# A change to a kernel

A Trainium2 kernel in Tile. Each change is traced through the code before it is run; then its result is given, and at the end why.

## The inputs

From the reference program:

~~~python
D_MODEL = 1024
BATCH = 1
SEQ = 512
DEPTH = 1
HEAD_DIM = 64
DSA_HEADS = 8
DIFF_HEADS = 4
DIFF_DIM = 64
IDX_HEADS = 8
IDX_DIM = 64
TOPK_MAX = 256
D_FF = 4 * D_MODEL
ROPE_THETA = 10000.0
EPS = 1e-6
Q_BLOCK = 128
NEG = -1e30
DSA_W = DSA_HEADS * HEAD_DIM
DIFF_W = DIFF_HEADS * 2 * DIFF_DIM
MIX_W = DSA_W + DIFF_W
IN_SIZES = (DSA_W, DSA_W, DSA_W,
            IDX_HEADS * IDX_DIM, IDX_DIM, IDX_HEADS,
            DIFF_W, DIFF_W, DIFF_W)
IN_COLS = int(sum(IN_SIZES))
SPLIT_POINTS = tuple(int(v) for v in np.cumsum(IN_SIZES)[:-1])
f32 = jnp.float32
N_HEADS_ATTN = 8
N_KV_HEADS = 2
HEAD_DIM_ATTN = 64
ATTN_GROUP = N_HEADS_ATTN // N_KV_HEADS
WINDOW = 128
ATTN_BLOCK = WINDOW
N_REL_BUCKETS = 32
REL_MAX_DISTANCE = 128
N_HEADS_MLSTM = 4
HEAD_DIM_MLSTM = 128
MLSTM_CHUNK = 64
CONV_WIDTH = 5
ATTN_Q_W = N_HEADS_ATTN * HEAD_DIM_ATTN
ATTN_KV_W = N_KV_HEADS * HEAD_DIM_ATTN
MLSTM_W = N_HEADS_MLSTM * HEAD_DIM_MLSTM
MLSTM_GATE_W = 2 * 2 * N_HEADS_MLSTM
def setup_inputs(seed=0):
    out = dict(first_inputs(seed))
    for name, value in second_inputs(seed + 1).items():
        if name != "x":
            out[name + "_2"] = value
    return out
def setup_inputs(seed=0):
    import zlib
    import numpy as np
    out = dict(_drawn_inputs(seed))
    spreads = {}
    factors = {'g_post_mix': 2.721,
     'g_pre_mlp': 2.857,
     'g_post_mlp': 2.903,
     'lambda_q1': 8.0,
     'norm1_g_2': 8.0,
     'attn_q_gain_2': 8.0,
     'attn_k_gain_2': 8.0,
     'attn_sink_2': 8.0,
     'rel_bias_table_2': 2.926,
     'mlstm_conv_b_2': 64.0,
     'mlstm_out_gain_2': 8.0,
     'merge_b_2': 8.0,
     'norm2_g_2': 4.714,
     'b_router_group_2': 5.27,
     'b_router_expert_2': 7.163}
    for name, (base, spread) in spreads.items():
        noise = np.random.default_rng([zlib.crc32(name.encode()), seed]).standard_normal(out[name].shape)
        drawn = base * np.exp(spread * noise) if base else spread * noise
        out[name] = __import__('jax').numpy.asarray(drawn.astype(out[name].dtype))
    for name, factor in factors.items():
        out[name] = (out[name] * factor).astype(out[name].dtype)
    return out
~~~

## The kernel

This version passes the check below. Parts that the changes do not touch are left out, as marked.

~~~python
import math
from contextlib import ExitStack
import numpy as np
import concourse.bass as bass
import concourse.tile as tile
from concourse import mybir
F32 = mybir.dt.float32
F32R = mybir.dt.float32r
BF16 = mybir.dt.bfloat16
I32 = mybir.dt.int32
U32 = mybir.dt.uint32
AF = mybir.ActivationFunctionType
ALU = mybir.AluOpType
AX = mybir.AxisListType
PSUM = bass.MemoryType.PSUM
DRAM = bass.MemoryType.DRAM
P = 128
S = 512
NT = S // P
D = 1024
KD = D // P
# ... lines 22 to 76 left out
def tile_kernel(tc, I, out, dbg=None, stop=None):
# ... lines 78 to 80 left out
    const = root.enter_context(tc.tile_pool(name="const", bufs=1))
    small = root.enter_context(tc.tile_pool(name="small", bufs=4))
    wpool = tc.alloc_tile_pool(name="wpool", bufs=1)
    apool = tc.alloc_tile_pool(name="apool", bufs=1)
    hpool = tc.alloc_tile_pool(name="hpool", bufs=1, side="right")
    PS = {"pool": None, "lay": None}
    ident = const.tile([P, 128], F32, name="ident")
# ... lines 88 to 93 left out
    def uid():
        ctr[0] += 1
        return ctr[0]
    def psum_layout(**lay):
# ... lines 98 to 100 left out
        if lay:
            PS["pool"] = tc.alloc_tile_pool(name=f"ps{uid()}", bufs=1, space=PSUM, reuse_waits="tile")
# ... lines 103 to 106 left out
        nc.tensor.matmul(ps, ah, bh, start=first, stop=False)
        nc.tensor.matmul(ps, ah, bl, start=False, stop=False)
        nc.tensor.matmul(ps, al, bh, start=False, stop=last)
    def split(hi, lo, src, scale=None, lo_eng=nc.vector):
        if scale is None:
            nc.scalar.activation(hi, src, AF.Copy)
            return lo_eng.tensor_tensor(lo, src, hi.bitcast(F32), op=ALU.subtract)
        nc.scalar.activation(hi, src, AF.Copy, scale=scale)
        return nc.vector.scalar_tensor_tensor(lo, src, scale, hi.bitcast(F32), op0=ALU.mult, op1=ALU.subtract)
    WK = 2
    NRAW, NWS = 3, 12
    wload, lo_engine = [None], [nc.vector]
# ... lines 119 to 126 left out
        pool, tag, bufs = to
# ... lines 128 to 135 left out
    def lin_tok(A, w2d, cols, evac, KT=KD, r0=0, W=None):
        n = sum(c[1] for c in cols)
        W = W or weights(w2d, r0, KT, cols)
# ... lines 139 to 149 left out
    def lin_T(A, w2d, cols, evac, KT=KD, halves=None, W=None):
        nf = sum(c[1] for c in cols) // P
        W = W or weights(w2d, 0, KT, cols)
        def blk(ps, f, c0, c1, ks=range(KT)):
# ... lines 154 to 160 left out
        if halves:
            pss = [bank(tag) for tag in halves]
# ... lines 163 to 187 left out
    def run(*gens):
        for g in gens:
            for _ in g:
                pass
# ... lines 192 to 210 left out
    def transpose4(src, nblk=4):
        ps = bank("t")
# ... lines 213 to 229 left out
    def norm_to_A(xt, grow, t):
# ... lines 231 to 235 left out
        ss = small.tile([P, 1], F32, tag="ss", name=f"ss{uid()}")
        nc.vector.tensor_tensor(ss, s2[:, 0:1], s2[:, 1:2], op=ALU.add)
        rs = rstd(ss, 1, 1.0 / D)
        for c in range(2):
            cl = slice(c * 512, (c + 1) * 512)
# ... lines 241 to 260 left out
    hp = nrm.enter_context(tc.tile_pool(name="nrm1", bufs=1))
    gv = hpool.tile([P, D], F32, tag="h", bufs=2, name="gv")[0:KD, 0:P]
# ... lines 263 to 267 left out
    for t in range(NT):
        xt.append(hp.tile([P, D], F32, name=f"xt{t}"))
# ... lines 270 to 276 left out
    for t in range(NT):
        for half in range(2):
            ps = transpose4(xt[t][:, half * 512:(half + 1) * 512])
            for j in range(4):
                k = half * 4 + j
                split(Ah[:, k, t * P:(t + 1) * P], Al[:, k, t * P:(t + 1) * P], ps[:, j * P:(j + 1) * P],
                      scale=gx[:, k:k + 1])
    for t in range(NT):
        h = hpool.tile([P, D], F32, tag="h", bufs=2, name=f"h{uid()}")
        ss = small.tile([P, 1], F32, tag="ss", name=f"ss{uid()}")
# ... lines 287 to 293 left out
    ap1 = att.enter_context(tc.tile_pool(name="att1", bufs=1, reuse_waits="tile"))
# ... lines 295 to 324 left out
    apA = spa.enter_context(tc.tile_pool(name="sparse", bufs=1, reuse_waits="tile"))
# ... lines 326 to 335 left out
        nc.vector.tensor_tensor(dst, t1, t2, op=ALU.add)
# ... lines 337 to 342 left out
    def ev_idx0(t, ps):
# ... lines 344 to 349 left out
        def post():
            tp = transpose4(r[:, 256:384], 1)
            cl = slice(t * P, (t + 1) * P)
# ... lines 353 to 358 left out
    def ev_rope(dst):
        def ev(t, ps):
            r = a2("r")
            rope(r.rearrange("p (h d) -> p h d", d=64), ps, t, 8)
            def post():
                tp = transpose4(r)
# ... lines 365 to 398 left out
    def softmax_scores(q, k, b, mask, scale, accum=None):
        n = (b + 1) * P
        ps = bank("s")
# ... lines 402 to 410 left out
        ps = transpose4(p, b + 1)
# ... lines 412 to 414 left out
    def pipeline(items, *stages):
        st = {}
        for i in range(len(items) + len(stages) - 1):
# ... lines 418 to 420 left out
            yield
    mt = {}
    oaT = big(apA, "oaT")
    def a_qk(it, _):
# ... lines 425 to 431 left out
    def a_pv(it, pT):
# ... lines 433 to 436 left out
        for kb in range(b + 1):
            nc.tensor.matmul(o_ps[:, h % 4, :], pT[:, kb * P:(kb + 1) * P], va[:, kb, h, :],
                             start=kb == 0, stop=kb == b)
        if h % 4 == 3:
            rc = small.tile([P, 4], F32, tag="rc4", name=f"rca{uid()}")
# ... lines 442 to 446 left out
        if h == 7:
            ps = transpose4(mt["a"])
            nc.scalar.activation(oaT[:, :, b * P:(b + 1) * P], ps.rearrange("p (j t) -> p j t", t=P), AF.Copy)
# ... lines 450 to 452 left out
    def d_qk(it, _):
# ... lines 454 to 456 left out
        acc = small.tile([P, 2], F32, tag="acc", bufs=8, name=f"acc{uid()}")
        p = [softmax_scores(qdT[o:o + 64, h, b * P:(b + 1) * P], kdT[o:o + 64, h, :n], b, mask, 0.125,
                            acc[:, k:k + 1]) for k, o in enumerate((0, 64))]
        rc = small.tile([P, 2], F32, tag="rc", bufs=8, name=f"rc{uid()}")
        nc.vector.reciprocal(rc, acc)
        nc.vector.tensor_scalar(rc[:, 1:2], rc[:, 1:2], nlam, None, op0=ALU.mult)
        nc.scalar.activation(p[1][:, :n], p[1][:, :n], AF.Copy, scale=rc[:, 1:2])
        nc.vector.scalar_tensor_tensor(p[0][:, :n], p[0][:, :n], rc[:, 0:1], p[1][:, :n], op0=ALU.mult, op1=ALU.add)
        return p[0]
    def d_pv(it, pT):
# ... lines 467 to 470 left out
        for kb in range(b + 1):
# ... lines 472 to 475 left out
        ss = small.tile([P, 4], F32, tag="ss4", name=f"ssd{b}")
        m = a2("mt")
        for h in range(4):
            nc.scalar.activation(m[:, h * P:(h + 1) * P], o_ps[:, h * P:(h + 1) * P], AF.Square,
                                 accum_out=ss[:, h:h + 1])
        rs = rstd(ss, 4, 1.0 / 128)
# ... lines 482 to 484 left out
        ps = transpose4(m)
        split(mixh[:, 4:8, b * P:(b + 1) * P], mixl[:, 4:8, b * P:(b + 1) * P],
              ps.rearrange("p (j t) -> p j t", t=P))
        blocks[0] += 1
    y = yq.tile([P, NT, D], F32, tag="y", name="y")
    w_out = I["w_out"][0]
    w_up = I["w_up"][0]
    def out_a(c):
        return lin_tok(A, w_out, [(c * 512, 512)],
                       lambda t, ps: nc.scalar.activation(y[:, t, c * 512:(c + 1) * 512], ps, AF.Copy), KT=4)
    bh = lambda nh: [(b, h) for b in range(NT) for h in range(nh)]
    run(lin_tok(A, w_in, cols_i, ev_idx0, W=per_row(us)), lin_tok(A, w_in, [(O_QI + 256, 256)], ev_idx1),
        lin_tok(A, w_in, [(O_QA, 512)], ev_rope(qaT)))
    weave((chain(lin_tok(A, w_in, [(O_KA, 512)], ev_rope(kaT)),
                 lin_tok(A, w_in, [(O_VA, 512)], lambda t, ps: nc.scalar.activation(
                     va[:, t, :, 0:64], ps.rearrange("p (h d) -> p h d", d=64), AF.Copy, scale=rx[:, t:t + 1]))), 16),
          (chain(scores(), best(1)), 40))
    weave((chain(lin_tok(A, w_in, [(O_VD, 512)], lambda t, ps: nc.scalar.activation(
                     vd[:, t, :], ps, AF.Copy, scale=rx[:, t:t + 1])),
# ... lines 504 to 507 left out
    for c in range(4):
        split(mixh[:, c, :], mixl[:, c, :], oaT[:, c, :])
    spa.close()
    xp = tc.alloc_tile_pool(name="xp", bufs=1, side="right", reuse_waits="tile")
    x1 = xp.tile([P, NT, D], F32, name="x1")
    for t in range(NT):
        nc.sync.dma_start(x1[:, t, :], x_in[t * P:(t + 1) * P, :])
    nrm = ExitStack()
    hp = nrm.enter_context(tc.tile_pool(name="nrm2", bufs=1, side="right", reuse_waits="tile"))
    g_post = load_row(hp, I["g_post_mix"], D, bufs=1)
    g_pre2 = load_row(hp, I["g_pre_mlp"], D, tag="grow2", bufs=1)
    def add_normed(t, y0, y1, st, g, gn):
        ss = small.tile([P, 1], F32, tag="ss", name=f"ss{uid()}")
        nc.vector.tensor_tensor(ss, st[:, 0, t:t + 1], st[:, 1, t:t + 1], op=ALU.add)
        rs = rstd(ss, 1, 1.0 / D)
        for c, (src, dst) in enumerate((y0, y1)):
            cl = slice(c * 512, (c + 1) * 512)
            nc.vector.scalar_tensor_tensor(dst, src, rs, g[:, cl], op0=ALU.mult, op1=ALU.mult)
            eng = nc.vector if c else nc.gpsimd
            eng.tensor_tensor(x1[:, t, cl], x1[:, t, cl], dst, op=ALU.add)
        norm_to_A(x1[:, t, :], gn, t)
    up0 = []
    def out_d():
        st = small.tile([P, 2, NT], F32, tag="st", bufs=2, name="st_mix")
        W = [per_row([wunit(w_out, 512 + u * WK * P, [(c * 512, 512)], *([(hp, "wx", 4)] if c else []))
# ... lines 533 to 536 left out
        for t in range(NT):
            while blocks[0] <= t:
                yield
            for c in range(2):
                ps = bank("mm")
                for k in range(4):
                    mm3(ps, mixh[:, 4 + k, t * P:(t + 1) * P], mixl[:, 4 + k, t * P:(t + 1) * P],
                        W[c][k][0], W[c][k][1], k == 0, k == 3)
# ... lines 545 to 548 left out
                yield
# ... lines 550 to 565 left out
    yq.release()
    mlp = ExitStack()
    up = mlp.enter_context(tc.tile_pool(name="mlp", bufs=1, reuse_waits="tile"))
    hp = up
    uT = up.tile([P, DFF // P, S], F32, name="uT")
    y = up.tile([P, NT, 512], F32, name="y2")
    def ev_up(c):
        def ev(f, ps):
            u = uT[:, c * 4 + f, :]
            nc.scalar.activation(u, ps, AF.Relu)
            nc.vector.tensor_tensor(u, u, u, op=ALU.mult)
        return ev
    dram = root.enter_context(tc.tile_pool(name="dram", bufs=1, space=DRAM))
    y_d = dram.tile([2 * S, D], F32, name="y_d")
    def clear_y(pool):
        zero = pool.tile([P, D], F32, name=f"zero{uid()}")
        nc.gpsimd.memset(zero, 0.0)
        for t in range(NT):
# ... lines 584 to 592 stand in the diff
            psum_layout(mm=5, t=3)
        else:
            run(lin_T(A, w_up, [(c * 512, 512)], ev_up(c)))
    g_post = load_row(up, I["g_post_mlp"], D, bufs=1)
    g_pre2 = load_row(up, I["norm1_g_2"], D, tag="grow2", bufs=1)
    def split_u(s, t0, t1):
        k = s % 2 * 4
        split(Ah[:, k:k + 4, t0:t1], Al[:, k:k + 4, t0:t1], uT[:, s * 4:s * 4 + 4, t0:t1])
    def lin_down(c, evac):
        cols = [(c * 512, 512)]
        ns = DFF // 512
        pss = [bank("mm") for _ in range(NT)]
        def step(t, s, W):
            for k in range(4):
                j = s % 2 * 4 + k
                mm3(pss[t], Ah[:, j, t * P:(t + 1) * P], Al[:, j, t * P:(t + 1) * P], W[k][0], W[k][1],
                    s == 0 and k == 0, s == ns - 1 and k == 3)
        for s in range(ns - 2):
            W = weights(w_down, s * 512, 4, cols)
# ... lines 612 to 616 left out
            for t in range(NT):
                step(t, s, W)
        W = weights(w_down, (ns - 2) * 512, 8, cols)
        split_u(ns - 2, 0, S)
        split_u(ns - 1, 0, S)
        for t in range(NT):
            step(t, ns - 2, W[0:4])
            tick()
            step(t, ns - 1, W[4:8])
            tick()
            evac(t, pss[t])
    st = small.tile([P, 2, NT], F32, tag="st", bufs=2, name="st_mlp")
    def ev0(t, ps):
        j = up.tile([P, 512], F32, tag="y1t", bufs=2, name=f"jk{uid()}")
        nc.scalar.activation(j, ps, AF.Square, accum_out=st[:, 0, t:t + 1])
        nc.vector.tensor_copy(y[:, t, :], ps)
    def ev1(t, ps):
        y1 = up.tile([P, 512], F32, tag="y1t", bufs=2, name=f"y1t{uid()}")
        nc.scalar.activation(y1, ps, AF.Square, accum_out=st[:, 1, t:t + 1])
# ... lines 636 to 638 left out
    dump("x1", x1)
    x1_d = dram.tile([S, D], F32, name="x1_d")
    for t in range(NT):
        nc.sync.dma_start(x1_d[t * P:(t + 1) * P, :], x1[:, t, :])
# ... lines 643 to 658 left out
    tp2 = att.enter_context(tc.tile_pool(name="tmp2", bufs=1, reuse_waits="tile"))
    ap2 = att.enter_context(tc.tile_pool(name="att2", bufs=1, reuse_waits="tile"))
    def a2(nm):
        return tp2.tile([P, 512], F32, tag="a2", bufs=7, name=f"{nm}{uid()}")
    gq = tc.alloc_tile_pool(name="gq", bufs=1, side="right", reuse_waits="tile")
# ... lines 664 to 669 left out
    for i, nm in enumerate(("attn_q_gain_2", "attn_k_gain_2")):
        for k in range(2):
            nc.sync.dma_start(vrow[64 + i:65 + i, k * 64:(k + 1) * 64], I[nm])
    ps = bank("t")
    nc.tensor.transpose(ps[:, 0:74], vrow, ident[0:74, 0:74])
# ... lines 675 to 687 left out
    ps = bank("t")
# ... lines 689 to 703 left out
    gv = gq.tile([P, NT, 2, 65], F32, name="gv")
    nc.gpsimd.memset(gv[:, :, :, 64:65], 1.0)
    def ev_gq(t, ps):
        r = a2("gq")
        nc.scalar.activation(r, ps, AF.Square)
        ss = small.tile([P, 8], F32, tag="ss8", name=f"ss8{uid()}")
        nc.vector.tensor_reduce(ss, r.rearrange("p (h d) -> p h d", d=64), axis=AX.X, op=ALU.add)
        rs = rstd(ss, 8, 1.0 / 64)
        nc.vector.tensor_tensor(r.rearrange("p (h d) -> p h d", d=64), ps.rearrange("p (h d) -> p h d", d=64),
                                rs[:, :, None].to_broadcast([P, 8, 64]), op=ALU.mult)
        for i in range(2):
            stack_heads(gqs[:, i * 4:i * 4 + 4], tp2.tile([P, 4, P], F32R, tag="a2", bufs=7, name=f"hl{uid()}"),
                        r[:, i * 256:(i + 1) * 256], t, eye)
    def ev_gkv(t, ps):
        r = a2("gk")
        nc.scalar.activation(gv[:, t, :, 0:64], ps[:, 128:256].rearrange("p (h d) -> p h d", d=64), AF.Copy)
        nc.scalar.activation(r[:, 0:128], ps[:, 0:128], AF.Square)
        ss = small.tile([P, 8], F32, tag="ss8", name=f"ss8{uid()}")
        nc.vector.tensor_reduce(ss[:, 0:2], r[:, 0:128].rearrange("p (h d) -> p h d", d=64), axis=AX.X, op=ALU.add)
        rs = rstd(ss[:, 0:2], 2, 1.0 / 64)
# ... lines 724 to 727 left out
        def post():
            tp = transpose4(r, 2)
            cl = slice(t * P, (t + 1) * P)
            split(gkh[:, :, cl], gkl[:, :, cl], tp[:, 0:256].rearrange("p (j t) -> p j t", t=P),
                  scale=vecs[:, 65:66])
        later(post)
    run(lin_tok(A, w_in2, [(0, 512)], ev_gq))
    run(lin_tok(A, w_in2, [(512, 256)], ev_gkv))
# ... lines 736 to 779 left out
    nc.scalar.activation(fl(e_), fl(e_), AF.Exp, scale=-1.0)
# ... lines 781 to 798 left out
    B = [g32(f"B{i}") for i in range(4)]
# ... lines 800 to 862 left out
    def g_qk(it, _):
# ... lines 864 to 873 left out
        ps = bank("s")
# ... lines 875 to 881 left out
        nc.scalar.activation(sm[:, :w], sm[:, :w], AF.Exp, scale=-1.0, bias=nb)
        return sm, k0, k1, w
    def g_tr(it, r):
        sm, k0, k1, w = r
        tp = transpose4(sm, k1 - k0 + 1)
        pT = a2("gpT")
        if it[1] % 2:
            nc.vector.tensor_copy(pT[:, :w], tp[:, :w])
        else:
            nc.scalar.activation(pT[:, :w], tp[:, :w], AF.Copy)
        return pT, k0, k1
    def g_pv(it, r):
# ... lines 894 to 899 left out
        for kb in range(k0, k1 + 1):
            nc.tensor.matmul(o_ps[:, n, 0:65], pT[:, (kb - k0) * P:(kb - k0 + 1) * P], gv[:, kb, h // 4, :],
# ... lines 902 to 904 left out
        es = small.tile([P, NT], F32, tag="es", name=f"es{h}")
        nc.scalar.activation(es, gs["nb", h], AF.Exp, bias=sink[:, h:h + 1])
        rc = small.tile([P, NT], F32, tag="rc4", name=f"rcg{h}")
# ... lines 908 to 914 left out
        if h % 2 == 1:
            tp = transpose4(gs["mt"])
            nc.scalar.activation(yaT[:, h // 2, :], tp, AF.Copy)
    flush()
    weave((chain(lin_T(A, w_in2, [(768, 512)], ev_conv(mq, 0)),
                 lin_T(A, w_in2, [(1280, 512)], ev_conv(mk, 4)),
                 lin_tok(A, w_in2, [(1792, 512)], lambda t, ps: nc.scalar.activation(
                     mv[:, t, :, 0:128], ps.rearrange("p (h d) -> p h d", d=128), AF.Copy))), 24),
# ... lines 923 to 931 left out
    def m_weights(h, r):
        for d in range(2):
            rp = bank("t")
            for T in range(NT):
                k = T if d == 0 else NT - 1 - T
                nc.tensor.transpose(rp[:, T * P:(T + 1) * P], mu[:, d, k, h:h + 1].to_broadcast([P, P]), ident)
# ... lines 938 to 941 left out
            for Sb in range(NT):
                kS = Sb if d == 0 else NT - 1 - Sb
                for T in (range(Sb, NT) if d == 0 else range(Sb + 1)):
                    src = rd if T == Sb else rp
                    nc.scalar.activation(w[:, wo(d, Sb, T):wo(d, Sb, T) + P], src[:, T * P:(T + 1) * P], AF.Exp,
                                         scale=-1.0, bias=B[abs(T - Sb)][:, d, kS, h:h + 1])
            r.append(w)
            yield
    def m_scores(h, wt):
        for Sb in range(NT):
# ... lines 952 to 958 left out
            yield
    def m_values(h, wt):
        hh = a2("hh")
        ss = small.tile([P, NT], F32, tag="ss4", name=f"ssm{h}")
        mt = a2("mmt")
        for T in range(NT):
            num = bank("o").rearrange("p (d c) -> p d c", d=2)
            for d in range(2):
                srcs = list(range(T + 1)) if d == 0 else list(range(T, NT))
# ... lines 968 to 970 left out
            rc = small.tile([P, 2], F32, tag="rc", bufs=8, name=f"rcm{uid()}")
# ... lines 972 to 977 left out
            nc.scalar.activation(mt[:, T * P:(T + 1) * P], hT, AF.Square, accum_out=ss[:, T:T + 1])
            yield
        rs = rstd(ss, NT, 1.0 / 128)
# ... lines 981 to 983 left out
        tp = transpose4(mt)
        nc.scalar.activation(ymT[:, h, :], tp, AF.Copy)
    def mlstm():
        wts = [[] for _ in range(4)]
        yield from m_weights(0, wts[0])
        for h in range(4):
            yield from m_scores(h, wts[h])
            if h < 3:
                yield from m_weights(h + 1, wts[h + 1])
            yield from m_values(h, wts[h])
    gate_d = dram.tile([16, P, S], F32, name="gate_d")
    def ev_gate(q):
        def ev(f, ps):
            g = wtp.tile([P, S], F32, tag="gt", bufs=3, name=f"gt{q}{f}")
            nc.scalar.activation(g, ps, AF.Tanh, scale=0.5, bias=mb(q * 4 + f))
# ... lines 999 to 1012 left out
    xp = tc.alloc_tile_pool(name="xp2", bufs=1, side="right", reuse_waits="tile")
    x2 = xp.tile([P, NT, D], F32, name="x2")
    for t in range(NT):
        nc.sync.dma_start(x2[:, t, :], x1_d[t * P:(t + 1) * P, :])
# ... lines 1017 to 1025 left out
    yml = br.tile([P, 4, S], F32R, name="yml")
    split(yah, yal, yaT)
    split(ymh, yml, ymT)
    uh, ul = Ah, Al
    for c in range(2):
        g1 = gate[:, c * 4:c * 4 + 4, :]
        g2 = gate[:, 8 + c * 4:12 + c * 4, :]
        def ev_a(f, ps):
            nc.vector.scalar_tensor_tensor(g1[:, f, :], g1[:, f, :], 1.0, ps, op0=ALU.add, op1=ALU.mult)
        def ev_m(f, ps):
            nc.vector.scalar_tensor_tensor(g2[:, f, :], g2[:, f, :], 1.0, ps, op0=ALU.add, op1=ALU.mult)
            nc.vector.tensor_tensor(g1[:, f, :], g1[:, f, :], g2[:, f, :], op=ALU.add)
            split(uh[:, c * 4 + f, :], ul[:, c * 4 + f, :], g1[:, f, :], scale=0.5)
        run(lin_T((yah, yal), I["w_branch_attn_2"][0], [(c * 512, 512)], ev_a, KT=4))
        run(lin_T((ymh, yml), I["w_branch_mlstm_2"][0], [(c * 512, 512)], ev_m, KT=4))
    br.release()
    yp.release()
    NE = 32
# ... lines 1044 to 1050 stand in the diff
    rt1 = tc.alloc_tile_pool(name="rt1", bufs=1, reuse_waits="tile")
    wr = rt1.tile([P, KD, 36], F32, name="wr")
    nc.sync.dma_start(wr[:, :, 0:4], I["w_router_group_2"][0].rearrange("(k p) g -> p k g", p=P))
    nc.sync.dma_start(wr[:, :, 4:36], I["w_router_expert_2"][0].rearrange("(k p) g -> p k g", p=P))
    nc.vector.tensor_tensor(wr, wr, gcol[:, :, None].to_broadcast([P, KD, 36]), op=ALU.mult)
    rb = rt1.tile([P, 36], F32, name="rb")
    nc.sync.dma_start(rb[:, 0:4], row_bcast(I["b_router_group_2"], 0, 4))
    nc.sync.dma_start(rb[:, 4:36], row_bcast(I["b_router_expert_2"], 0, 32))
    g_n2 = load_row(rt1, I["norm2_g_2"], D, bufs=1)
    LG = rtp.tile([P, NT, 36], F32, name="LG")
    h_d = dram.tile([S, D], F32, name="h_d")
    s2 = rt1.tile([P, NT, 2], F32, name="s2")
    def ev_o(c):
        def ev(t, ps):
            xc = x2[:, t, c * 512:(c + 1) * 512]
            nc.vector.tensor_tensor(xc, xc, ps, op=ALU.add)
            nc.scalar.activation(ps, xc, AF.Square, accum_out=s2[:, t, c:c + 1])
            hT = rt1.tile([P, 4, P], F32, tag="hT", bufs=2, name=f"hT2_{t}{c}")
# ... lines 1069 to 1077 left out
            def post():
                tp = transpose4(xc)
                nc.scalar.activation(hT.rearrange("p j t -> p (j t)"), tp, AF.Copy)
# ... lines 1081 to 1084 left out
            ss = small.tile([P, 1], F32, tag="ss", name=f"ss{uid()}")
            nc.vector.tensor_tensor(ss, s2[:, t, 0:1], s2[:, t, 1:2], op=ALU.add)
            rs[t] = rstd(ss, 1, 1.0 / D)
            h = rt1.tile([P, D], F32, tag="h", bufs=2, name=f"h2_{t}")
            for c_ in range(2):
                cl = slice(c_ * 512, (c_ + 1) * 512)
                nc.vector.scalar_tensor_tensor(h[:, cl], x2[:, t, cl], rs[t], g_n2[:, cl], op0=ALU.mult, op1=ALU.mult)
            nc.gpsimd.dma_start(h_d[t * P:(t + 1) * P, :], h)
        return ev
    rs = {}
    run(lin_tok(A, I["w_out_2"][0], [(0, 512)], ev_o(0)))
    run(lin_tok(A, I["w_out_2"][0], [(512, 512)], ev_o(1)))
    flush()
    dump("x2", x2)
    if stop == "x2":
        for q in (rt1, apool, wpool, rawp, rtp, xp):
            q.release()
        psum_layout()
        root.close()
        return
    rt1.release()
    apool.release()
    wpool.release()
    mo = ExitStack()
# ... lines 1109 to 1115 stand in the diff
        pool, tag, bufs = (rawp, "near", NEAR) if q < NEAR else (mp, "far", RING - NEAR)
# ... lines 1117 to 1135 stand in the diff
    ready += [fetch(plan.pop(0)) for _ in range(RING - NEAR)]
    def unit():
        if not ready:
            ready.append(fetch(plan.pop(0)))
        return ready.pop(0)
    def rt(nm, shape, dt=F32):
        return rtp.tile([P] + list(shape), dt, name=nm)
    iota = rt("iota", [128])
    nc.sync.dma_start(iota, cst[:, C_IOTA:C_IOTA + 128])
    io64 = rt("io64", [128])
    nc.sync.dma_start(io64, cst[:, C_IO64:C_IO64 + 128])
    hp_ = rt("half", [1])
    nc.sync.dma_start(hp_, cst[:, C_HALF:C_HALF + 1])
    ltb = rt("ltb", [128], BF16)
    oneb = rt("oneb", [128], BF16)
    recw = rt("recw", [2 * NT, NE])
    ltf = recw.rearrange("p q e -> p (q e)")[:, 0:128]
    nc.sync.dma_start(ltf, cst[:, C_LT:C_LT + 128])
    nc.vector.tensor_copy(ltb, ltf)
    nc.vector.memset(oneb, 1.0)
    tokc = rt("tokc", [8])
    nc.sync.dma_start(tokc, cst[:, C_TOK:C_TOK + 8])
    g4 = LG[:, :, 0:4]
    gm = rt("gm", [NT])
    nc.vector.tensor_reduce(gm, g4, axis=AX.X, op=ALU.max)
    gmb = gm[:, :, None].to_broadcast([P, NT, 4])
    oh4 = rt("oh4", [NT, 4])
    nc.vector.tensor_tensor(oh4, g4, gmb, op=ALU.is_equal)
    nc.vector.scalar_tensor_tensor(oh4, oh4, -1000.0, iota[:, None, 0:4].to_broadcast([P, NT, 4]),
                                   op0=ALU.mult, op1=ALU.add)
    gix = rt("gix", [NT])
    nc.vector.tensor_reduce(gix, oh4, axis=AX.X, op=ALU.min)
    nc.vector.tensor_tensor(oh4, oh4, gix[:, :, None].to_broadcast([P, NT, 4]), op=ALU.is_equal)
    esel = rt("esel", [NT, 8, 4])
    nc.vector.tensor_tensor(esel, LG[:, :, 4:36].rearrange("p t (g j) -> p t j g", g=4),
                            oh4[:, :, None, :].to_broadcast([P, NT, 8, 4]), op=ALU.mult)
    ein = rt("ein", [NT, 8])
    nc.vector.tensor_reduce(ein, esel, axis=AX.X, op=ALU.add)
    v8 = rt("v8", [NT, 8])
    i8 = rt("i8", [NT, 8], U32)
# ... lines 1176 to 1178 left out
    eid = rt("eid", [NT, 2])
# ... lines 1180 to 1182 left out
    ohe = rt("ohe", [2 * NT, NE])
    nc.vector.tensor_tensor(ohe, iota[:, None, 0:NE].to_broadcast([P, 2 * NT, NE]),
                            eid.rearrange("p t j -> p (t j)")[:, :, None].to_broadcast([P, 2 * NT, NE]),
                            op=ALU.is_equal)
    ohs = rt("ohs", [NT, NE], BF16)
# ... lines 1188 to 1190 left out
    for t in range(NT + 1):
        dst = pps[:, t * NE:(t + 1) * NE]
        for u in range(t):
            nc.tensor.matmul(dst, oneb, ohs[:, u, :], start=u == 0, stop=t == NT and u == NT - 1)
        if t < NT:
            nc.tensor.matmul(dst, ltb, ohs[:, t, :], start=t == 0, stop=True)
    prod = recw
    for t in range(NT):
        nc.vector.tensor_tensor(prod[:, 2 * t:2 * t + 2, :], ohe[:, 2 * t:2 * t + 2, :],
                                pps[:, None, t * NE:(t + 1) * NE].to_broadcast([P, 2, NE]), op=ALU.mult)
    pj = rt("pj", [2 * NT])
    nc.vector.tensor_reduce(pj, prod, axis=AX.X, op=ALU.add)
    rec = rt("rec", [2 * NT, NE], F32R)
    nc.vector.tensor_tensor(rec, ohe, tokc[:, :, None].to_broadcast([P, 2 * NT, NE]), op=ALU.mult)
    wgt = rt("wgt", [NT, 2])
    cmaxi = rt("cmaxi", [1], I32)
    cnti = rt("cnti", [NE], I32)
    def weigh():
        nc.vector.tensor_copy(cnti, pps[:, NT * NE:(NT + 1) * NE])
        gex = rt("gex", [NT, 4])
        nc.vector.tensor_tensor(gex, g4, gmb, op=ALU.subtract)
        nc.scalar.activation(gex, gex, AF.Exp)
        pg = rt("pg", [NT])
        nc.vector.tensor_reduce(pg, gex, axis=AX.X, op=ALU.add)
        nc.vector.reciprocal(pg, pg)
        e2 = rt("e2", [NT])
        nc.vector.tensor_tensor(e2, v8[:, :, 1], v8[:, :, 0], op=ALU.subtract)
        nc.scalar.activation(e2, e2, AF.Exp)
        den = rt("den", [NT])
# ... lines 1220 to 1223 left out
        cmax = rt("cmax", [1])
        nc.vector.tensor_reduce(cmax, pps[:, NT * NE:(NT + 1) * NE], axis=AX.X, op=ALU.max)
        nc.vector.tensor_copy(cmaxi, cmax)
        nc.vector.tensor_tensor(recw, ohe, wgt.rearrange("p t j -> p (t j)")[:, :, None].to_broadcast(
            [P, 2 * NT, NE]), op=ALU.mult)
    def onehots(ohp, base, io):
        oh = []
        for q in range(2 * NT):
            oh.append(ohp[:, q, :])
            nc.vector.tensor_scalar(oh[q], io, float(base), pj[:, q:q + 1], op0=ALU.add, op1=ALU.is_equal)
        return oh
    def slot_rows(pool, ps, oh, nm):
        for q in range(2 * NT):
            nc.tensor.matmul(ps, oh[q], rec[:, q], start=q == 0, stop=q == 2 * NT - 1)
        orf = pool.tile([P, NE], F32, name=f"orf{nm}")
        nc.vector.tensor_scalar(orf, ps, 0.0, 100001.0, op0=ALU.is_equal, op1=ALU.mult)
        nc.vector.scalar_tensor_tensor(orf, ps, -1.0, orf, op0=ALU.add, op1=ALU.add)
        ori = pool.tile([P, NE], I32, name=f"ori{nm}")
        nc.vector.tensor_copy(ori, orf)
        tki = pool.tile([P, NE], I32, name=f"tki{nm}")
        last = nc.vector.tensor_scalar(tki, ori, 1, None, op0=ALU.arith_shift_right)
        return orf, ori, tki, last
    def slot_weights(pool, ps, oh, nm):
        wsl = pool.tile([P, NE], F32, name=f"wsl{nm}")
        for q in range(2 * NT):
            nc.tensor.matmul(ps, oh[q].bitcast(F32), recw[:, q], start=q == 0, stop=q == 2 * NT - 1)
        nc.vector.tensor_copy(wsl, ps)
        return wsl
# ... lines 1252 to 1258 stand in the diff
        orf, _, tki, _ = slot_rows(rtp, tps_[:, blk * NE:(blk + 1) * NE], oh, f"m{blk}")
        g_, last = by_halves(f"gi{blk}", tki)
        if blk == 0:
            routed = last
            tail_ = tc.issue_after(last.ins)
# ... lines 1264 to 1287 stand in the diff
    def tr_bank(nm):
        return tr_ps.tile([P, 512], F32, tag="tr", name=f"{nm}{uid()}")
    def expert_x(xs, blk=""):
        xv = xs.rearrange("s (p j) -> s j p", j=4)
        tp = tr_bank("xt")
        for j in range(4):
            nc.tensor.transpose(tp[:, j * P:(j + 1) * P], xv[:, j, :], ident)
# ... lines 1295 to 1317 stand in the diff
        for k in range(4):
# ... lines 1319 to 1357 stand in the diff
        with tc.issue_after(first.ins):
            for i in (1, 2):
                xsb.append(mp.tile([P, 512], F32, name=f"xs{i}"))
                nc.gpsimd.memset(xsb[i], 0.0)
                gather(xsb[i], gi_[0][:, seq[i]:seq[i] + 1])
            for i in range(2):
                nc.gpsimd.memset(x1b[i], 0.0)
# ... lines 1365 to 1427 stand in the diff
    ovs = ExitStack()
    op = ovs.enter_context(tc.tile_pool(name="ov", bufs=1, reuse_waits="tile"))
    ops = ovs.enter_context(tc.tile_pool(name="ov_ps", bufs=1, space=PSUM))
    tb_i = dram.tile([2, NE, P], I32, name="tb_i")
    tb_w = dram.tile([NE, P], F32, name="tb_w")
    def overflow(blk):
        tb = ops.tile([P, 512], F32, tag="tr", name=f"tb{blk}")
        oh = onehots(op.tile([P, 2 * NT, P], F32R, tag="ohp", name=f"ohp{blk}"), blk * P, iota)
        _, orr, tk, _ = slot_rows(op, tb[:, 0:NE], oh, f"o{blk}")
        ws_ = slot_weights(op, tb[:, NE:2 * NE], oh, f"o{blk}")
        nc.sync.dma_start(tb_i[0].rearrange("e p -> p e"), tk)
        nc.sync.dma_start(tb_i[1].rearrange("e p -> p e"), orr)
        nc.sync.dma_start(tb_w.rearrange("e p -> p e"), ws_)
        with tc.For_i(0, NE, 1) as i:
            idx = op.tile([P, 2], I32, tag="idx", name=f"idx{blk}")
            wv = op.tile([P, 1], F32, tag="wv", name=f"wv{blk}")
            for k in range(2):
                nc.sync.dma_start(idx[:, k:k + 1], tb_i[k][bass.ds(i, 1), :].rearrange("o p -> p o"))
            nc.sync.dma_start(wv, tb_w[bass.ds(i, 1), :].rearrange("o p -> p o"))
            xs = op.tile([P, D], F32, tag="xs", name=f"oxs{blk}")
            nc.vector.memset(xs, 0.0)
            gather(xs, idx[:, 0:1], h_d[:, :])
            xT = op.tile([P, KD, P], F32, tag="xT", name=f"oxT{blk}")
            xv = xs.rearrange("s (p j) -> s j p", j=KD)
            for half in range(2):
                tp = ops.tile([P, 512], F32, tag="tr", name=f"otp{blk}{half}")
                for j in range(4):
                    nc.tensor.transpose(tp[:, j * P:(j + 1) * P], xv[:, half * 4 + j, :], ident)
                nc.vector.tensor_copy(xT[:, half * 4:half * 4 + 4, :].rearrange("p j s -> p (j s)"), tp)
            gu = []
            for nm, w_ in (("g", wg_d), ("u", wu_d)):
                w = op.tile([P, KD, 512], F32, tag="w" + nm, name=f"ow{nm}{blk}")
                nc.sync.dma_start(w, w_[bass.ds(i, 1)].rearrange("o (p j) f -> p (o j) f", j=KD))
                ps = ops.tile([P, 512], F32, tag="p" + nm, name=f"op{nm}{blk}")
                for j in range(KD):
                    nc.tensor.matmul(ps, xT[:, j, :], w[:, j, :], start=j == 0, stop=j == KD - 1)
                gu.append(ps)
            a_ = op.tile([P, 512], F32, tag="act", name=f"oact{blk}")
            nc.scalar.activation(a_, gu[0], AF.Silu)
            nc.vector.tensor_tensor(a_, a_, gu[1], op=ALU.mult)
            tp = ops.tile([P, 512], F32, tag="tr", name=f"oat{blk}")
            av = a_.rearrange("s (p j) -> s j p", j=4)
            for j in range(4):
                nc.tensor.transpose(tp[:, j * P:(j + 1) * P], av[:, j, :], ident)
            aT = op.tile([P, 4, P], F32, tag="aT", name=f"oaT{blk}")
            nc.vector.tensor_copy(aT.rearrange("p j s -> p (j s)"), tp)
            w = op.tile([P, 4, D], F32, tag="wd", name=f"owd{blk}")
            nc.sync.dma_start(w, wd_d[bass.ds(i, 1)].rearrange("o (p j) d -> p (o j) d", j=4))
            ys = op.tile([P, D], F32, tag="ys", name=f"oys{blk}")
            for dh in range(2):
                ps = ops.tile([P, 512], F32, tag=f"py{dh}", name=f"opy{blk}{dh}")
                for j in range(4):
                    nc.tensor.matmul(ps, aT[:, j, :], w[:, j, dh * 512:(dh + 1) * 512], start=j == 0, stop=j == 3)
                nc.scalar.activation(ys[:, dh * 512:(dh + 1) * 512], ps, AF.Copy, scale=wv)
            scatter(ys, idx[:, 1:2], y_d[:, :])
    most = nc.values_load(cmaxi[0:1, 0:1], min_val=0, max_val=S)
    with tc.If(most > P):
        clear_y(op)
        overflow(1)
        with tc.If(most > 2 * P):
            overflow(2)
            with tc.If(most > 3 * P):
                overflow(3)
        for t in range(NT):
            yt = op.tile([P, 2048], F32, tag="yt", bufs=2, name=f"yt{uid()}")
            nc.sync.dma_start(yt, y_d[2 * t * P:2 * (t + 1) * P, :].rearrange("(p j) d -> p (j d)", j=2))
            for k in range(2):
                nc.vector.tensor_tensor(x2[:, t, :], x2[:, t, :], yt[:, k * D:(k + 1) * D], op=ALU.add)
            nc.sync.dma_start(out[0, t * P:(t + 1) * P, :], x2[:, t, :])
# ... lines 1497 to 1506 left out
def kernel(**inputs):
# ... lines 1508 to 1511 left out
    for name in _INS:
        a = np.ascontiguousarray(inputs[name])
        arrays[f"in_{name}_dram"] = a
        args[name] = nc.dram_tensor(f"in_{name}_dram", a.shape, mybir.dt.from_np(a.dtype), kind="ExternalInput").ap()
    c = constants()
    arrays["in_cst_dram"] = c
    args["cst"] = nc.dram_tensor("in_cst_dram", c.shape, F32, kind="ExternalInput").ap()
    out = nc.dram_tensor("out_0_dram", (1, S, D), F32, kind="ExternalOutput").ap()
# ... lines 1520 to 1523 left out
~~~

## The check

Each version is built for the chip and then run in the instruction-level simulator with its race detector on. The run must end, and the outputs must be finite and agree with the reference within bounds. A version can fail by a data race, a semaphore race, a deadlock, NaN or inf, wrong values, a read of memory that it has not written, or a refusal by the build. The simulator fills memory that was never written with NaN and refuses most reads of bytes that still belong to an earlier tile. Tile gives a tile its slot at its first write; tiles of one tag take their slots in the order in which the code first writes them, while other ready work may be reordered; a deadlock over slots is found when the kernel is built.

## Change 1, to the kernel above

~~~diff
--- before.py
+++ after.py
@@ -584,9 +584,6 @@
             nc.sync.dma_start(y_d[2 * t * P:2 * (t + 1) * P, :].rearrange("(p j) d -> p j d", j=2),
                               zero[:, None, :].to_broadcast([P, 2, D]))
     for c in range(DFF // 512):
-        if c == 4:
-            with tc.issue_after(wload[0].ins):
-                clear_y(up)
         if c == 0:
             run(lin_T(A, w_up, [(0, 512)], ev_up(0), halves="ssoo", W=per_row(up0)))
             flush()
@@ -1044,7 +1041,6 @@
     SLOTS = 64
     NEAR = 4
     RING = 9
-    DIRECT = 2
     rtp = tc.alloc_tile_pool(name="rt", bufs=1, side="right", reuse_waits="tile")
     rawp = tc.alloc_tile_pool(name="rawp", bufs=1, side="right", reuse_waits="tile")
     psum_layout(mm=4, t=3, s=1)
@@ -1109,7 +1105,6 @@
     mp = mo.enter_context(tc.tile_pool(name="moe", bufs=1, reuse_waits="tile"))
     wg_d, wu_d, wd_d = I["w_expert_gate_2"][0], I["w_expert_up_2"][0], I["w_expert_down_2"][0]
     nf = [0]
-    loads = []
     def fetch(srcs):
         q = nf[0] % RING
         nf[0] += 1
@@ -1117,19 +1112,18 @@
         raw = pool.tile([P, 4096], F32, tag=tag, bufs=bufs, name=f"mr{uid()}")
         for i, src in enumerate(srcs):
             dst = raw[:, i * 2048:(i + 1) * 2048]
-            loads.append(nc.sync.dma_start(dst if len(src.shape) == 2 else dst.rearrange("p (c d) -> p c d", c=2), src))
+            nc.sync.dma_start(dst if len(src.shape) == 2 else dst.rearrange("p (c d) -> p c d", c=2), src)
         return raw
     def src_gu(e, h):
         return [w_[e].rearrange("(h p j) f -> h p (j f)", h=2, j=4)[h] for w_ in (wg_d, wu_d)]
     def src_d(e):
         return [wd_d[e].rearrange("(h c p) d -> h p c d", h=2, c=2)[h] for h in range(2)]
-    seq = list(range(NE))[::-1]
+    seq = [(e + NE // 2) % NE for e in range(NE)]
     plan = []
     for i in range(NE + 1):
-        if i < NE:
-            plan += [src_gu(seq[i], 0), src_gu(seq[i], 1)]
-        if i:
-            plan.append(src_d(seq[i - 1]))
+        gu_ = [src_gu(seq[i], 0), src_gu(seq[i], 1)] if i < NE else []
+        dn_ = [src_d(seq[i - 1])] if i else []
+        plan += dn_ + gu_ if i == NE - 1 else gu_ + dn_
     ready = [fetch(plan.pop(0)) for _ in range(NEAR)]
     xsb = [mp.tile([P, 512], F32, name="xs0")]
     nc.gpsimd.memset(xsb[0], 0.0)
@@ -1252,7 +1246,7 @@
     def by_halves(nm, rows):
         r = rt(nm, [NE], I32)
         return r, nc.vector.tensor_scalar(r, rows, 2.0, hp_[:, 0:1], op0=ALU.mult, op1=ALU.add)
-    gi_, si_, wsl, tkf = [], [], [], []
+    gi_, wsl, tok = [], [], []
     tps_ = bank("t")
     for blk in range(2):
         oh = onehots(mp.tile([P, 2 * NT, P], F32R, tag="ohp", bufs=1, name=f"ohp{blk}"), blk * SLOTS, io64)
@@ -1264,24 +1258,27 @@
             tail_.__enter__()
             weigh()
         gi_.append(g_)
-        tkf.append(tki)
-        si_.append(by_halves(f"si{blk}", orf)[0])
+        tok.append(rt(f"tok{blk}", [NE]))
+        nc.vector.tensor_copy(tok[blk], tki)
         wsl.append(slot_weights(rtp, tps_[:, (2 + blk) * NE:(3 + blk) * NE], oh, f"m{blk}"))
+    io512 = rt("io512", [S])
+    for t in range(NT):
+        nc.vector.tensor_scalar(io512[:, t * P:(t + 1) * P], iota, float(t * P), None, op0=ALU.add)
     tail_.__exit__(None, None, None)
     psum_layout()
     ps_moe = ExitStack()
     gu_ps = ps_moe.enter_context(tc.tile_pool(name="gu_ps", bufs=2, space=PSUM))
-    yy_ps = ps_moe.enter_context(tc.tile_pool(name="yy_ps", bufs=2, space=PSUM))
-    b1_ps = ps_moe.enter_context(tc.tile_pool(name="b1_ps", bufs=2, space=PSUM))
+    yy_ps = ps_moe.enter_context(tc.tile_pool(name="yy_ps", bufs=1, space=PSUM))
+    b1_ps = ps_moe.enter_context(tc.tile_pool(name="b1_ps", bufs=1, space=PSUM))
     tr_ps = ps_moe.enter_context(tc.tile_pool(name="tr_ps", bufs=2, space=PSUM))
+    dr_ps = ps_moe.enter_context(tc.tile_pool(name="dr_ps", bufs=2, space=PSUM))
     h_h = h_d.rearrange("s (h d) -> (s h) d", h=2)
-    y_h = y_d.rearrange("s (h d) -> (s h) d", h=2)
     def gather(xs, idx, src=h_h):
         n = src.shape[0]
         return nc.gpsimd.indirect_dma_start(out=xs, out_offset=None, in_=src,
                                      in_offset=bass.IndirectOffsetOnAxis(ap=idx, axis=0),
                                      bounds_check=n - 1, oob_is_err=False)
-    def scatter(ys, idx, dst=y_h):
+    def scatter(ys, idx, dst):
         n = dst.shape[0]
         nc.gpsimd.indirect_dma_start(out=dst, out_offset=bass.IndirectOffsetOnAxis(ap=idx, axis=0),
                                      in_=ys, in_offset=None, bounds_check=n - 1, oob_is_err=False)
@@ -1295,23 +1292,41 @@
         xT = mp.tile([P, 4, P], F32, tag=f"xT{blk}", bufs=1 if blk else 2, name=f"xT{blk}{uid()}")
         nc.vector.tensor_copy(xT.rearrange("p j s -> p (j s)"), tp)
         return xT
-    def gu_half(ps, xT, W, h, q):
+    def gu_half(ps, xT, W, h, q, between=None):
         wv = W.rearrange("p (w j f) -> p w j f", w=2, j=4)
         for j in range(4):
             for c in range(4):
                 nc.tensor.matmul(ps[c * 32:(c + 1) * 32, 0:256].rearrange("s (w f) -> s w f", w=2),
                                  xT[:, j, h * 64 + q * 32:h * 64 + (q + 1) * 32], wv[:, :, j, c * P:(c + 1) * P],
                                  start=h == 0 and j == 0, stop=h == 1 and j == 3)
+            if between and j % 2:
+                next(between, None)
+    def gu_half64(ps, xT, W, h):
+        wv = W.rearrange("p (w j f) -> p w j f", w=2, j=4)
+        for j in range(4):
+            for c in range(2):
+                nc.tensor.matmul(ps[c * 64:(c + 1) * 64, :].rearrange("s (w f) -> s w f", w=2),
+                                 xT[:, j, h * 64:(h + 1) * 64], wv[:, :, j, c * 256:(c + 1) * 256],
+                                 start=h == 0 and j == 0, stop=h == 1 and j == 3)
     def expert_act(a_, ps):
-        nc.scalar.activation(a_, ps[:, 0:P], AF.Silu)
-        nc.vector.tensor_tensor(a_, a_, ps[:, P:2 * P], op=ALU.mult)
-    def expert_aT(acts, blk=""):
+        n = a_.shape[-1]
+        nc.scalar.activation(a_, ps[:, 0:n], AF.Silu)
+        nc.vector.tensor_tensor(a_, a_, ps[:, n:2 * n], op=ALU.mult)
+    def expert_aT(acts):
         tp = tr_bank("at")
         for q in range(2):
             nc.tensor.transpose(tp[:, q * P:(q + 1) * P], acts[q], ident)
-        aT = mp.tile([P, 4, 64], F32, tag=f"aT{blk}", bufs=1 if blk else 2, name=f"aT{blk}{uid()}")
-        nc.scalar.activation(aT.rearrange("p c (q s) -> p c q s", q=2),
-                             tp[:, 0:256].rearrange("p (q c s) -> p c q s", q=2, c=4), AF.Copy)
+        aT = mp.tile([P, 4, 64], F32, tag="aT", bufs=2, name=f"aT{uid()}")
+        nc.scalar.activation(aT.rearrange("p k (q s) -> p k q s", q=2),
+                             tp[:, 0:256].rearrange("p (q k s) -> p k q s", q=2, k=4), AF.Copy)
+        return aT
+    def expert_aT64(a_):
+        tp = tr_bank("at")
+        for b in range(2):
+            nc.tensor.transpose(tp[:, b * P:(b + 1) * P], a_[:, b * P:(b + 1) * P], ident)
+        aT = mp.tile([P, 4, 64], F32, tag="aT1", bufs=1, name=f"aT1{uid()}")
+        nc.scalar.activation(aT.rearrange("p (c b) s -> p b c s", b=2),
+                             tp[:, 0:256].rearrange("p (b c s) -> p b c s", b=2, c=2), AF.Copy)
         return aT
     def expert_down(ps, aT, W):
         wv = W.rearrange("p (k d) -> p k d", k=4)
@@ -1319,39 +1334,28 @@
             for c in range(2):
                 nc.tensor.matmul(ps[c * 64:(c + 1) * 64, :], aT[:, k, :], wv[:, k, c * 512:(c + 1) * 512],
                                  start=k == 0, stop=k == 3)
-    direct, own = [], []
-    def owners(e):
-        o = owned[:, len(own) * S:(len(own) + 1) * S]
-        tf = small.tile([P, 1], F32, tag="ss", name=f"tkf{e}")
-        nc.vector.tensor_copy(tf, tkf[0][:, e:e + 1])
+    def expert_y(e, ps, blk, bufs=2):
+        own = mp.tile([P, S], F32R, tag=f"own{blk}", bufs=bufs, name=f"own{uid()}")
+        nc.vector.tensor_scalar(own, io512, tok[blk][:, e:e + 1], None, op0=ALU.is_equal)
+        w_ = wsl[blk][:, e:e + 1]
+        yh = mp.tile([P, 512], F32R, tag=f"yh{blk}", bufs=bufs, name=f"yh{uid()}")
+        yl = mp.tile([P, 512], F32R, tag=f"yl{blk}", bufs=bufs, name=f"yl{uid()}")
+        split(yh, yl, ps, scale=w_)
+        return own, yh, yl
+    def add_y(y_, last=False):
+        own, yh, yl = y_
         for t in range(NT):
-            nc.vector.tensor_scalar(o[:, t * P:(t + 1) * P], iota, float(t * P), tf, op0=ALU.add, op1=ALU.is_equal)
-        own.append(o)
-    def expert_y(e, ps, blk, to_y_d):
-        ys = mp.tile([P, 512], F32, tag="ys", bufs=4, name=f"ys{uid()}")
-        nc.scalar.activation(ys, ps, AF.Copy, scale=wsl[blk][:, e:e + 1])
-        if to_y_d:
-            scatter(ys, si_[blk][:, e:e + 1])
-        else:
-            direct.append(ys)
-    def add_y(t):
-        yt = rawp.tile([P, 4096], F32, tag="near", bufs=NEAR, name=f"yt{uid()}")[:, 0:2048]
-        with tc.issue_after(loads[-1].ins):
-            nc.sync.dma_start(yt, y_d[2 * t * P:2 * (t + 1) * P, :].rearrange("(p j) d -> p (j d)", j=2))
-        for cl, eng in ((slice(0, 640), nc.vector), (slice(640, D), nc.gpsimd)):
-            for k in range(2):
-                eng.tensor_tensor(x2[:, t, cl], x2[:, t, cl], yt[:, k * D:(k + 1) * D][:, cl], op=ALU.add)
-    def add_direct(t):
-        pss = [tr_bank("dr") for _ in range(2)]
-        for i in range(DIRECT):
+            pss = [dr_ps.tile([P, 512], F32, tag="dr", name=f"dr{uid()}") for _ in range(2)]
+            for k, part in enumerate((yh, yl)):
+                for h in range(2):
+                    hs = slice(h * 64, (h + 1) * 64)
+                    nc.tensor.matmul(pss[h], own[hs, t * P:(t + 1) * P], part[hs, :], start=k == 0, stop=k == 1)
             for h in range(2):
-                hs = slice(h * 64, (h + 1) * 64)
-                nc.tensor.matmul(pss[h], own[i][hs, t * P:(t + 1) * P], direct[i][hs, :],
-                                 start=i == 0, stop=i == DIRECT - 1)
-        for h in range(2):
-            cl = slice(h * 512, (h + 1) * 512)
-            nc.vector.tensor_tensor(x2[:, t, cl], x2[:, t, cl], pss[h], op=ALU.add)
-        nc.sync.dma_start(out[0, t * P:(t + 1) * P, :], x2[:, t, :])
+                cl = slice(h * 512, (h + 1) * 512)
+                nc.vector.tensor_tensor(x2[:, t, cl], x2[:, t, cl], pss[h], op=ALU.add)
+            if last:
+                nc.sync.dma_start(out[0, t * P:(t + 1) * P, :], x2[:, t, :])
+            yield
     x1b = [mp.tile([P, 512], F32, name=f"xb{i}") for i in range(2)]
     with tc.issue_after(routed.ins):
         first = gather(xsb[0], gi_[0][:, seq[0]:seq[0] + 1])
@@ -1365,63 +1369,63 @@
                 gather(x1b[i], gi_[1][:, seq[i]:seq[i] + 1])
         xT = expert_x(xsb[0])
     gather(xsb[0], gi_[0][:, seq[3]:seq[3] + 1])
-    acts = [[mp.tile([P, P], F32, name=f"act{q}{i}") for q in range(4)] for i in range(2)]
+    acts = [[mp.tile([P, P], F32, name=f"act{q}{i}") for q in range(2)] for i in range(2)]
+    act1 = [mp.tile([P, 256], F32, name=f"act1{i}") for i in range(2)]
     for a_ in acts:
-        for q in (1, 2, 3):
-            nc.gpsimd.memset(a_[q], 0.0)
-    cnt = {}
+        nc.gpsimd.memset(a_[1], 0.0)
+    cnt, ys = {}, {}
+    def down(j):
+        W = unit()
+        ps = yy_ps.tile([P, 512], F32, tag="yy", name=f"yy{j}")
+        expert_down(ps, aT, W)
+        ys[j] = expert_y(seq[j], ps, 0)
+        with tc.If(cnt[j] > SLOTS):
+            aT1 = expert_aT64(act1[j % 2])
+            ps1 = b1_ps.tile([P, 512], F32, tag="b1", name=f"yv{j}")
+            expert_down(ps1, aT1, W)
+            run(add_y(expert_y(seq[j], ps1, 1, bufs=1)))
     for i in range(NE + 1):
-        e = seq[i] if i < NE else None
-        f = seq[i - 1] if i else None
-        if i < NE:
-            cnt[i] = nc.values_load(cnti[0:1, e:e + 1], min_val=0, max_val=S)
-            W = [unit()]
-            ps = gu_ps.tile([P, 512], F32, tag="gu", name=f"gu{e}")
-            gu_half(ps, xT, W[0], 0, 0)
-        if i:
-            aT = expert_aT(acts[(i - 1) % 2][0:2])
-        if i < NE:
-            x0 = xT
-            if i + 1 < NE:
-                xT = expert_x(xsb[(i + 1) % 3])
-                if i + 4 <= NE - 1:
-                    gather(xsb[(i + 1) % 3], gi_[0][:, seq[i + 4]:seq[i + 4] + 1])
-            W.append(unit())
-            gu_half(ps, x0, W[1], 1, 0)
-            a_ = acts[i % 2]
-            expert_act(a_[0], ps)
-            def more(x_, q):
-                ps1 = b1_ps.tile([P, 512], F32, tag="b1", name=f"g{q}v{e}")
-                for h in range(2):
-                    gu_half(ps1, x_, W[h], h, q % 2)
-                expert_act(a_[q], ps1)
-            with tc.If(cnt[i] > 32):
-                more(x0, 1)
-                with tc.If(cnt[i] > SLOTS):
-                    x1 = expert_x(x1b[i % 2], "1")
-                    more(x1, 2)
-                    with tc.If(cnt[i] > 96):
-                        more(x1, 3)
-            if i + 2 < NE:
-                gather(x1b[i % 2], gi_[1][:, seq[i + 2]:seq[i + 2] + 1])
-        if i:
-            W = unit()
-            ps = yy_ps.tile([P, 512], F32, tag="yy", name=f"yy{f}")
-            expert_down(ps, aT, W)
-            expert_y(f, ps, 0, i - 1 < NE - DIRECT)
-            with tc.If(cnt[i - 1] > SLOTS):
-                aT1 = expert_aT(acts[(i - 1) % 2][2:4], "1")
-                ps1 = b1_ps.tile([P, 512], F32, tag="b1", name=f"yv{f}")
-                expert_down(ps1, aT1, W)
-                expert_y(f, ps1, 1, True)
-        if i == NE - DIRECT - 1:
-            owned = mp.tile([P, DIRECT * S], F32, tag="ohp", bufs=1, name="owned")
-            for k in range(NE - DIRECT, NE):
-                owners(seq[k])
-    for t in range(NT):
-        add_y(t)
-    for t in range(NT):
-        add_direct(t)
+        if i == NE:
+            run(add_y(ys.pop(i - 2)))
+        if i >= NE - 1:
+            aT = expert_aT(acts[(i - 1) % 2])
+            down(i - 1)
+        if i == NE:
+            break
+        e = seq[i]
+        cnt[i] = nc.values_load(cnti[0:1, e:e + 1], min_val=0, max_val=S)
+        adds = add_y(ys.pop(i - 2)) if i > 1 else iter(())
+        W = [unit()]
+        a_ = acts[i % 2]
+        ps = gu_ps.tile([P, 512], F32, tag="gu", name=f"gu{e}")
+        gu_half(ps, xT, W[0], 0, 0, adds)
+        ps1 = b1_ps.tile([P, 512], F32, tag="b1", name=f"gv{e}")
+        with tc.If(cnt[i] > 32):
+            gu_half(ps1, xT, W[0], 0, 1)
+        if 0 < i < NE - 1:
+            aT = expert_aT(acts[(i - 1) % 2])
+        x0 = xT
+        if i + 1 < NE:
+            xT = expert_x(xsb[(i + 1) % 3])
+            if i + 4 <= NE - 1:
+                gather(xsb[(i + 1) % 3], gi_[0][:, seq[i + 4]:seq[i + 4] + 1])
+        W.append(unit())
+        gu_half(ps, x0, W[1], 1, 0, adds)
+        expert_act(a_[0], ps)
+        with tc.If(cnt[i] > 32):
+            gu_half(ps1, x0, W[1], 1, 1)
+            expert_act(a_[1], ps1)
+        with tc.If(cnt[i] > SLOTS):
+            x1 = expert_x(x1b[i % 2], "1")
+            ps2 = b1_ps.tile([P, 512], F32, tag="b1", name=f"gw{e}")
+            for h in range(2):
+                gu_half64(ps2, x1, W[h], h)
+            expert_act(act1[i % 2], ps2)
+        if i + 2 < NE:
+            gather(x1b[i % 2], gi_[1][:, seq[i + 2]:seq[i + 2] + 1])
+        if 0 < i < NE - 1:
+            down(i - 1)
+    run(add_y(ys.pop(NE - 1), last=True))
     mo.close()
     rawp.release()
     ps_moe.close()
~~~

### Trace

1. The hunks, in order.
 - Phase 1 no longer runs `clear_y(up)`.
 - `DIRECT` and `loads` go.
 - `seq` becomes (e+16)%32, and `plan` puts the down unit first at i=31.
 - `si_` and `tkf` become `tok`, and `io512` is added in `rtp`.
 - PSUM pools become gu 2, yy 1, b1 1, tr 2, dr 2.
 - `y_h` goes, and `scatter` takes an explicit dst.
 - `gu_half` gains `between`; `gu_half64` and `expert_aT64` are new; `expert_act` takes its width from its tile.
 - `expert_y` makes `own`, `yh` and `yl`; `add_y` multiplies them into x2.
 - `acts` falls to two tiles per parity and `act1` is new.
 - The main loop is rewritten around `down`.

2. Removed clear. Does anything still read y_d before it is cleared? The main loop no longer scatters to it. The overflow branch runs `clear_y(op)` before `overflow(1)`, then reads y_d, all inside `tc.If(most > P)`. Each remaining scatter passes `y_d[:, :]`. Closed by that `clear_y(op)`.

3. Plan against consumption.
 - i=0 queues gu, gu, and the loop takes two units.
 - i=1..30 queue gu, gu, down(i-1). The loop takes two, then `down(i - 1)` takes one.
 - i=31 queues down(30), gu, gu. The loop calls `down(30)` at the top, then `unit()` twice.
 - i=32 queues down(31), and `down(31)` takes it.
 The total is 64+32=96 on both sides, so no unit is misread.

4. The generator. `gu_half` calls `next` at j=1 and j=3, and two halves give four calls. `add_y` yields after each of four t, so all four row blocks are added. At i=2 it pops ys[0], made at the end of i=1. At i=31, ys[30] is made before ys[29] is popped, which puts two live tiles on tags with bufs=2. At i=32, ys[30] is drained, `down(31)` makes ys[31], and the last call writes `out`. An expert above 64 tokens adds its second block inside `down`, before that last call. Every contribution precedes the output DMA.

5. PSUM. 2+1+1+2+2=8 banks. Does b1 with one slot lock? gv is first written in the first If above 32 and last read by `expert_act(a_[1], ps1)`. gw comes after it and ends in its own If, and yv follows in `down`. At i=31, `down(30)` precedes gv. Lifetimes do not overlap in code order. In `add_y`, each t takes two dr banks and both are read before the next t. The row tiles 0-63 and 64-127 write separate banks, `pss[0]` and `pss[1]`, as the Trainium skill's PSUM page requires of different row tiles.

6. `gu_half64`: c=0 and 1 write partitions 0-63 and 64-127, 2x256=512 columns, one bank. Start at h=0, j=0 clears only the quadrants each one writes. `expert_act` with n=256 reads 0:256 and 256:512. A row c*64+s holds F=c*256+b*128+f. The transpose puts it at b*128+c*64+s, and `"p (c b) s -> p b c s"` stores it at k=2c+b, so F=k*128+f, which is `src_d`'s order. Correct.

7. `gv` is split across two Ifs on the same `cnt[i]`: start at h=0 in the first, stop at h=1 in the second. W[0] and xT are still held. Both are taken or neither, so `ps1` is complete when it is read.

8. Unwritten data. `acts[..][1]` gets a memset and `acts[..][0]` is written every trip. `act1` is written in full and read only under the same count above 64. An old quarter in `acts[..][1]` is finite and meets weight 0. An empty slot has ori=100000 and tok=50000, which matches no column of `io512` (0..511).

9. Values. The `expert_down` row c*64+s is slot s, D half c. `own` row h*64+s carries the same slot's token, since `io64` repeats the slots in both halves. `own` is 0 or 1, and `yh`+`yl` keep the scaled product. `split` reads one PSUM operand and one SBUF operand, which is legal on VectorE. Both matmul operands are F32R.

10. SBUF space during the expert phase. Does the growth fit? The moe pool, per partition:
 - far: 5 x 16384 = 81920
 - xs0-2: 6144
 - ohp: 8x128x4 = 4096
 - xT: 4096, xT1: 2048
 - aT: 2048, aT1: 1024
 - xb: 4096
 - acts: 4 x 512 = 2048, act1: 2 x 1024 = 2048
 - own0, yh0, yl0: 6 x 2048 = 12288
 - own1, yh1, yl1: 3 x 2048 = 6144
 The sum is 128000. `rawp` near is 4 x 16384 = 65536 and `x2` is 16384, which brings it to 209920.

11. `rtp` printed tiles: iota and io64 1024, ltb and oneb 512, recw 1024, esel 512, ein, v8 and i8 384, ohe 1024, ohs 256, rec 1024, cnti 128, LG 576, orf, ori and tki twice 768, gi 256, wsl 256, tok 256, io512 2048. That is 10048, plus a few hundred for small ones. With `ident` at 512 the total is at least 220480 bytes, before `small` and the other constants.

12. The Trainium skill's SBUF page gives 224 KiB less 16 KiB of descriptor scratch, about 208 KiB = 212992 bytes. The new total is about 7.5 KB above it. Does the same count condemn the passing kernel? There, `ys` took 4x2048=8192 in place of the 18432 of own, yh and yl. Its eight 512-byte acts equal acts plus act1, and `io512` was absent. That is 12288 less, near 208200, which fits with under 5 KB left. The count is consistent with the passing code, and the change overruns that remainder. apool, wpool and rt1 are released earlier, so they offer nothing more. Lines that might shrink the scratch are left out.

13. Weighing. Ordering, weight sequence, bank use and layouts close. The riskiest new access, `own` against `yh`/`yl` into the dr banks, closes by separate banks per half. The space total exceeds the usable SBUF on every schedule and would be met at build, before any run. The doubt is whether the hidden setup reserves the full 16 KiB. The forecast is a refusal for space.

Verdict before the run: the build refuses it (chance of passing: 40 in 100).

### Result

The version was refused by the build.

~~~text
ValueError: Not enough space for pool "moe" with 124 kb per partition, max_allocated=0 in MemoryType.SB. There was 114.84375 kb per partition left
  Pool allocated at kernel.py:1105
  line 1525, in kernel: tile_kernel(tc, args, out)
  line 1504, in tile_kernel: root.close()
~~~

## Trying a fix

Steps 10 to 12 found it: "moe" wants 124 kb, 114.84375 remain. Step 10's 125 kb shrinks because `act1{i}` reuses the default tags `act10`, `act11` of `act{q}{i}`. Separating those needs 10400 bytes back, so dead or briefly used slots are shared.

~~~diff
--- before.py
+++ after.py
@@ -1250,5 +1250,5 @@
     tps_ = bank("t")
     for blk in range(2):
-        oh = onehots(mp.tile([P, 2 * NT, P], F32R, tag="ohp", bufs=1, name=f"ohp{blk}"), blk * SLOTS, io64)
+        oh = onehots(mp.tile([P, 2 * NT, P], F32R, tag="ohp", bufs=2, name=f"ohp{blk}"), blk * SLOTS, io64)
         orf, _, tki, _ = slot_rows(rtp, tps_[:, blk * NE:(blk + 1) * NE], oh, f"m{blk}")
         g_, last = by_halves(f"gi{blk}", tki)
@@ -1325,5 +1325,5 @@
         for b in range(2):
             nc.tensor.transpose(tp[:, b * P:(b + 1) * P], a_[:, b * P:(b + 1) * P], ident)
-        aT = mp.tile([P, 4, 64], F32, tag="aT1", bufs=1, name=f"aT1{uid()}")
+        aT = mp.tile([P, 4, 64], F32, tag="aT", bufs=2, name=f"aTv{uid()}")
         nc.scalar.activation(aT.rearrange("p (c b) s -> p b c s", b=2),
                              tp[:, 0:256].rearrange("p (b c s) -> p b c s", b=2, c=2), AF.Copy)
@@ -1335,10 +1335,10 @@
                 nc.tensor.matmul(ps[c * 64:(c + 1) * 64, :], aT[:, k, :], wv[:, k, c * 512:(c + 1) * 512],
                                  start=k == 0, stop=k == 3)
-    def expert_y(e, ps, blk, bufs=2):
-        own = mp.tile([P, S], F32R, tag=f"own{blk}", bufs=bufs, name=f"own{uid()}")
+    def expert_y(e, ps, blk):
+        own = mp.tile([P, S], F32R, tag="own", bufs=2, name=f"own{uid()}")
         nc.vector.tensor_scalar(own, io512, tok[blk][:, e:e + 1], None, op0=ALU.is_equal)
         w_ = wsl[blk][:, e:e + 1]
-        yh = mp.tile([P, 512], F32R, tag=f"yh{blk}", bufs=bufs, name=f"yh{uid()}")
-        yl = mp.tile([P, 512], F32R, tag=f"yl{blk}", bufs=bufs, name=f"yl{uid()}")
+        yhl = mp.tile([P, 1024], F32R, tag="ohp", bufs=2, name=f"yhl{uid()}")
+        yh, yl = yhl[:, 0:512], yhl[:, 512:1024]
         split(yh, yl, ps, scale=w_)
         return own, yh, yl
@@ -1371,5 +1371,5 @@
     gather(xsb[0], gi_[0][:, seq[3]:seq[3] + 1])
     acts = [[mp.tile([P, P], F32, name=f"act{q}{i}") for q in range(2)] for i in range(2)]
-    act1 = [mp.tile([P, 256], F32, name=f"act1{i}") for i in range(2)]
+    act1 = [mp.tile([P, 256], F32, name=f"actv{i}") for i in range(2)]
     for a_ in acts:
         nc.gpsimd.memset(a_[1], 0.0)
@@ -1384,7 +1384,7 @@
             ps1 = b1_ps.tile([P, 512], F32, tag="b1", name=f"yv{j}")
             expert_down(ps1, aT1, W)
-            run(add_y(expert_y(seq[j], ps1, 1, bufs=1)))
+            run(add_y(expert_y(seq[j], ps1, 1)))
     for i in range(NE + 1):
-        if i == NE:
+        if i >= NE - 1:
             run(add_y(ys.pop(i - 2)))
         if i >= NE - 1:
@@ -1395,5 +1395,5 @@
         e = seq[i]
         cnt[i] = nc.values_load(cnti[0:1, e:e + 1], min_val=0, max_val=S)
-        adds = add_y(ys.pop(i - 2)) if i > 1 else iter(())
+        adds = add_y(ys.pop(i - 2)) if 1 < i < NE - 1 else iter(())
         W = [unit()]
         a_ = acts[i % 2]
~~~

The pool becomes 116736 bytes, 114 kb, under 114.84375. Each `own` and `ohp` slot pair holds one first block and one second block, because `ys[29]` is now added before `down(30)`. `aT` is read before its partner is written. Distinct activation tags give `acts[..][1]` and `act1` separate slots. The margin is 864 bytes; the risks are a slot shared through an If, `ps1` spanning two Ifs, or another hidden fault. A pass is likelier than not. Chance of passing: 77 in 100.

The patched version passed the check.

The run confirms that the patched version fits, builds and passes in the simulator; it was not run on a chip. It cures the fault. The tags `aT1`, `own1`, `yh1` and `yl1` go, while `xT1` stays. `yh` and `yl` now share the `ohp` slots, and `ys[29]` is added before `down(30)`, so that addition no longer interleaves with the last expert's `gu_half`. No run tested the tag rename alone, so a clash of `act10` and `act11` as a second fault is not proven.

## Why change 1 failed

A pool reserves, for every tag, its largest tile times `bufs`, whether or not the lifetimes overlap. Tiles with no written tag take their name as tag: that is likely here, and the message's total fits it.

Before the change `ys` took 8192 bytes and eight act tiles 4096, so `moe` needed 117760. Without the 2048 bytes of `io512`, 119648 would be free, which left 1888. The change adds 9216 to the pool and takes 2048 from the room, which is 9376 too many.

On a chip. The build refuses this version, so no program exists and nothing reaches a chip.

The trace in hindsight. The forecast of a refusal for space was right. Steps 10 to 12 decided it, though not with exact totals.
Step 10: "The sum is 128000" is false; the pool is 126976, since act10 and act11 are shared.
Step 12: "eight 512-byte acts equal acts plus act1" is false: 4096 against 3072 reserved. "12288 less" should be 11264, and for "about 7.5 KB above it" the real overrun is 9376 bytes over the space left. Its "near 208200" is too low, since the passing version had only 1888 bytes left.
Step 8 treats `acts[..][1]` and `act1` as separate storage and so misses the name clash. It is likely a second fault; no run reached it, and the name `actv{i}` removes it in the patched version.
Step 12 rested on left-out setup. The result settles that doubt: the space left was too small.

To carry over. When a change adds buffers and the memory is nearly full, add up every tag in bytes over all the pools open at that point. Expand the formatted names of tiles that have no written tag, to see whether two families in one pool yield the same string and so share slots.
